# A change to a kernel

A Trainium2 kernel in raw Bass. Each change is traced through the code before it is run; then its result is given, and at the end why.

## The inputs

From the reference program:

~~~python
D_MODEL = 1024
BATCH = 1
SEQ = 256
DEPTH = 2
CHUNK = 64
QBLOCK = 128
HEAD_DIM = 64
N_GROUPS = 4
GROUP_HEADS = D_MODEL // (N_GROUPS * HEAD_DIM)
GROUP_WIDTH = GROUP_HEADS * HEAD_DIM
D_MIX = N_GROUPS * GROUP_WIDTH
IDX_HEADS = 8
IDX_DIM = 32
TOPK_MAX = 256
T5_BUCKETS = 32
T5_MAX_DIST = 128
Q_LORA = 192
KV_LORA = 128
MLA_NOPE = HEAD_DIM
MLA_ROPE = HEAD_DIM // 2
MLA_V = HEAD_DIM
ROPE_THETA = 10000.0
LEFT_CHUNKS = 8
MAX_REL = 256
N_EXPERTS = 64
TOP_K = 8
D_EXPERT = D_MODEL // 4
D_SHARED = D_EXPERT
ROUTED_SCALE = 2.5
ALPHA = (2 * DEPTH) ** 0.25
BETA = (8 * DEPTH) ** -0.25
LN_EPS = 1e-5
RMS_EPS = 1e-6
IN_SIZES = (3 * GROUP_WIDTH, GROUP_HEADS, 3 * GROUP_WIDTH, IDX_HEADS * IDX_DIM, IDX_DIM, IDX_HEADS,
            Q_LORA, KV_LORA, MLA_ROPE, 3 * GROUP_WIDTH)
IN_SPLITS = tuple(int(v) for v in np.cumsum(IN_SIZES)[:-1])
D_IN = sum(IN_SIZES)
kernel_name = 'hybrid_fox_dsa_mla_chunkband_moe_deepnorm'
_drawn_inputs = setup_inputs
def setup_inputs(seed: int = 0) -> dict:
    key = jax.random.key(seed)
    ks = jax.random.split(key, 20)
    def nrm(k, shape, scale):
        return jax.random.normal(k, shape, jnp.float32) * scale
    return {
        'x': nrm(ks[0], (BATCH, SEQ, D_MODEL), 1.0),
        'w_in': nrm(ks[1], (DEPTH, D_MODEL, D_IN), D_MODEL ** -0.5),
        'b_forget': jax.random.uniform(ks[2], (DEPTH, GROUP_HEADS), jnp.float32, 1.0, 4.0),
        'mla_q_norm': 1.0 + nrm(ks[3], (DEPTH, Q_LORA), 0.02),
        'mla_kv_norm': 1.0 + nrm(ks[4], (DEPTH, KV_LORA), 0.02),
        'w_mla_uq': nrm(ks[5], (DEPTH, Q_LORA, GROUP_HEADS * (MLA_NOPE + MLA_ROPE)), Q_LORA ** -0.5),
        'w_mla_ukv': nrm(ks[6], (DEPTH, KV_LORA, GROUP_HEADS * (MLA_NOPE + MLA_V)), KV_LORA ** -0.5),
        't5_rel_bias': nrm(ks[7], (T5_BUCKETS, GROUP_HEADS), 0.5),
        'chunk_rel_bias': nrm(ks[8], (DEPTH, GROUP_HEADS, 2 * MAX_REL + 1), 0.5),
        'w_out': nrm(ks[9], (DEPTH, D_MIX, D_MODEL), BETA * D_MIX ** -0.5),
        'ln1_g': 1.0 + nrm(ks[10], (DEPTH, D_MODEL), 0.02),
        'ln1_b': nrm(ks[11], (DEPTH, D_MODEL), 0.02),
        'w_router': nrm(ks[12], (DEPTH, D_MODEL, N_EXPERTS), D_MODEL ** -0.5),
        'router_bias': nrm(ks[13], (DEPTH, N_EXPERTS), 0.01),
        'w_exp_gu': nrm(ks[14], (DEPTH, N_EXPERTS, D_MODEL, 2 * D_EXPERT), D_MODEL ** -0.5),
        'w_exp_down': nrm(ks[15], (DEPTH, N_EXPERTS, D_EXPERT, D_MODEL), BETA * D_EXPERT ** -0.5),
        'w_sh_gu': nrm(ks[16], (DEPTH, D_MODEL, 2 * D_SHARED), D_MODEL ** -0.5),
        'w_sh_down': nrm(ks[17], (DEPTH, D_SHARED, D_MODEL), BETA * D_SHARED ** -0.5),
        'ln2_g': 1.0 + nrm(ks[18], (DEPTH, D_MODEL), 0.02),
        'ln2_b': nrm(ks[19], (DEPTH, D_MODEL), 0.02),
    }
def setup_inputs(seed=0):
    import zlib
    import numpy as np
    out = dict(_drawn_inputs(seed))
    spreads = {}
    factors = {'mla_q_norm': 8.0, 'mla_kv_norm': 8.0}
    for name, (base, spread) in spreads.items():
        noise = np.random.default_rng([zlib.crc32(name.encode()), seed]).standard_normal(out[name].shape)
        drawn = base * np.exp(spread * noise) if base else spread * noise
        out[name] = __import__('jax').numpy.asarray(drawn.astype(out[name].dtype))
    for name, factor in factors.items():
        out[name] = (out[name] * factor).astype(out[name].dtype)
    return out
~~~

## The kernel

This version passes the check below. Parts that the changes do not touch are left out, as marked.

~~~python
from contextlib import ExitStack
import concourse.bass as bass
from concourse import mybir
F32 = mybir.dt.float32
F32R = mybir.dt.float32r
I32 = mybir.dt.int32
U32 = mybir.dt.uint32
U8 = mybir.dt.uint8
ALU = mybir.AluOpType
ACT = mybir.ActivationFunctionType
AX_X = mybir.AxisListType.X
P = 128
# ... lines 13 to 18 left out
def build(nc, x, w_in, b_forget, mla_q_norm, mla_kv_norm, w_mla_uq, w_mla_ukv, t5_rel_bias,
          chunk_rel_bias, w_out, ln1_g, ln1_b, w_router, router_bias, w_exp_gu, w_exp_down,
          w_sh_gu, w_sh_down, ln2_g, ln2_b, rope_tab, t5_onehot, ones_row, out):
    _, SEQ, D = x.shape
    DEPTH = w_in.shape[0]
    NE, FF = w_exp_gu.shape[1], w_exp_down.shape[2]
    NT = SEQ // P
    KC = D // P
    FC = FF // P
    NH = b_forget.shape[1]
    HD = D // 4 // NH
# ... lines 30 to 38 left out
    assert (NT, KC, FC, NH, HD, GW) == (2, 8, 2, 4, 64, 256)
# ... lines 40 to 49 left out
    NOUT = D // 256
    NPRE = NIN + NOUT
# ... lines 52 to 54 left out
    RING = 6
    SLOT_F = KC * (256 + NH)
    TOPK = 8
    NIT = NE // 4
    HALF = P // 2
    U12 = 3 * 4
    SH = 3
    NEXT = NPRE + 2
    def slot(k):
# ... lines 64 to 76 stand in the diff
    ctx = ExitStack()
    with ctx:
        at = [nc.sbuf_base + (-nc.sbuf_base) % 64]
        def sb(name, shape, dt=F32, where=None):
            cur = at if where is None else where
            size = 4
            for n in shape[1:]:
                size *= n
            t = nc.alloc_sbuf_tensor_at(name, shape, dt, offset=cur[0])
            cur[0] += size + (-size) % 32
            return t
        def sem(name):
            return ctx.enter_context(nc.semaphore(name))
        x_tok = sb("x_tok", [P, NT, D])
        x_hi = sb("x_hi", [P, KC, SEQ], F32R)
        x_lo = sb("x_lo", [P, KC, SEQ], F32R)
        t5_bias = sb("t5_bias", [P, 2, 2, SEQ])
        ln_g = sb("ln_g", [P, D])
        ln_b = sb("ln_b", [P, D])
# ... lines 96 to 111 left out
        silu = sb("silu", [P, FC, SEQ])
        gated = sb("gated", [P, FC, SEQ])
# ... lines 114 to 116 left out
        w_hi_odd = sb("w_hi_odd", [P, KC * (256 + NH)], F32R, where=rope_base)
        a_hi = sb("a_hi", [P, FC, SEQ], F32R)
        a_lo = sb("a_lo", [P, FC, SEQ], F32R)
# ... lines 120 to 136 left out
        raw_r = sb("raw_r", [P, RING, SLOT_F], F32R, where=list(at))
        raw = sb("raw", [P, RING, SLOT_F])
        shared_base = at[0]
        UNIT_F = 4 * 2 * FF
        KB8 = UNIT_F * 4
        shared_end = shared_base + 12 * KB8
        w_hi = [sb(f"w_hi{i}", [P, UNIT_F], F32R, where=[shared_base + o * KB8]) for i, o in enumerate((0, 1, 3))]
        mo = [shared_base + 4 * KB8]
        xg_b = sb("xg_b", [P, D], where=mo)
        xg_c = sb("xg_c", [P, D], where=mo)
        xb_hi = sb("xb_hi", [P, KC, P], F32R, where=mo)
        xb_lo = sb("xb_lo", [P, KC, P], F32R, where=mo)
        xc = sb("xc", [P, KC, P], where=mo)
        at_b_hi = sb("at_b_hi", [P, FC, P], F32R, where=mo)
        at_b_lo = sb("at_b_lo", [P, FC, P], F32R, where=mo)
        at_c = sb("at_c", [P, FC, P], where=mo)
        o_c = sb("o_c", [P, D], where=list(mo))
        o_hi = sb("o_hi", [P, D], F32R, where=mo)
        o_lo = sb("o_lo", [P, D], F32R, where=mo)
# ... lines 156 to 176 left out
        count_t = sb("count_t", [NE, SEQ], where=mo)
        key_row = sb("key_row", [NE, NE], where=mo)
        key_col = sb("key_col", [NE, 1], where=mo)
        rank = sb("rank", [NE, 1], where=mo)
# ... lines 181 to 186 stand in the diff
        assert shared_end <= nc.sbuf_usable_end, (shared_end, nc.sbuf_usable_end)
        w = [shared_base]
        w2 = [shared_base + KC * 2 * FF * 4]
        w_hi_even = sb("w_hi_even", [P, KC * 256], F32R, where=list(w2))
        x_t = sb("x_t", [P, KC, SEQ], where=w2)
        mixed_hi = sb("mixed_hi", [P, KC, SEQ], F32R, where=w2)
        mq_tok = sb("mq_tok", [P, NT, NH, MQ], where=list(w))
# ... lines 194 to 197 left out
        assert w[0] <= shared_base + KC * 2 * FF * 4
# ... lines 199 to 203 left out
        w_hi_out = sb("w_hi_out", [P, 2, KC * 256], F32R, where=list(w))
        out_end = w[0] + 2 * KC * 256 * 4
# ... lines 206 to 209 left out
        setup_base = list(w)
# ... lines 211 to 230 left out
        lw = list(w)
# ... lines 232 to 236 left out
        mixed_lo = sb("mixed_lo", [P, KC, SEQ], F32R, where=w)
# ... lines 238 to 244 left out
        x_rows = nc.dram_tensor("x_by_token", (SEQ + 1, D), F32, kind="Internal").ap()
        TABLE = SEQ + 1 + P
        added_rows = nc.dram_tensor("sums_by_token", (2 * TABLE, D), F32, kind="Internal").ap()
# ... lines 248 to 250 left out
        x_loaded = sem("x_loaded")
        consts_loaded = sem("consts_loaded")
        pool_step = sem("pool_step")
        consts_built = sem("consts_built")
        t5_ps = sem("t5_ps")
# ... lines 256 to 262 stand in the diff
        first_hi_done = sem("first_hi_done")
        ln2_loaded = sem("ln2_loaded")
        PARAMS = 13
        PER = {}
        START = {}
        def layer_sem(name, n, start=0):
            s = sem(name)
            PER[s], START[s] = n, start
            return s
        split_done = layer_sem("split_done", SH - 1 + 6 * NIT)
        hi_done = layer_sem("hi_done", SH + 6 * NIT)
        unit_used = layer_sem("unit_used", SH + U12 * NIT, RING)
# ... lines 275 to 328 left out
        pool_turn = sem("pool_turn")
        order_turn = sem("order_turn")
        rank_turn = sem("rank_turn")
# ... lines 332 to 379 left out
        zeros_ready = sem("zeros_ready")
        spare_row_stored = sem("spare_row_stored")
# ... lines 382 to 390 left out
        x_next = layer_sem("x_next", NT, NT)
        x_stored = sem("x_stored")
        def done(layer, s, k):
            return layer * PER[s] + k + START[s]
        def unit_loaded(layer, k, extra=0):
# ... lines 396 to 403 stand in the diff
            return done(layer, s, it * 6 + (PER[s] - 6 * NIT + CAST[j] + 1))
        def read(sp, layer, k):
            if k < NIN:
                sp.wait_ge(job_ps, done(layer, job_ps, LAST_JOB[k] + 1))
            else:
                sp.wait_ge(outproj_ps, done(layer, outproj_ps, k - NIN + 2))
        def w_in_unit(layer, k):
            c0, n = UNITS[k]
            return w_in[layer, :, c0:c0 + n].rearrange("(p c) n -> p c n", c=KC)
        def in_slot(k, n, ring=raw):
            return ring[:, slot(k), 0:KC * n].rearrange("p (c n) -> p c n", c=KC)
        def width(k):
            return UNITS[k][1] if k < NIN else 256
        def high_part(k):
            flat = w_hi_out[:, k % 2] if k in (NIN, NIN + 1) else w_hi_odd if k % 2 else w_hi_even
            return flat[:, 0:KC * width(k)].rearrange("p (c n) -> p c n", c=KC)
# ... lines 420 to 427 stand in the diff
            gu3 = gu.rearrange("(p c) n -> p c n", c=KC)
            return [gu3[:, 0:4, :], gu3[:, 4:8, :], down.rearrange("(p c) n -> p c n", c=FC)]
        def features(f):
            first = FF * (f // FC) + f % FC
            return slice(first, FF * (f // FC + 1), FC)
# ... lines 433 to 435 left out
        def plan(g, t):
            return [(name, tile) for name, _, tile in PLAN].index((g, t))
# ... lines 438 to 445 left out
        def _(sp):
            for t in range(NT):
                sp.dma_start(x_tok[:, t, :], x[0, t * P:(t + 1) * P, :]).then_inc(x_loaded, 16)
            sp.dma_start(rope_cs[:], rope_tab.rearrange("(t p) a r -> p t a r", p=P)).then_inc(consts_loaded, 16)
            for layer in range(DEPTH):
                for k in range(NEXT):
                    if k == RING:
                        sp.wait_ge(x_next, done(layer, x_next, 0))
                        sp.wait_ge(t5_stored, 16)
# ... lines 455 to 461 stand in the diff
                        n = UNITS[k][1]
                        sp.dma_start(in_slot(k, n), w_in_unit(layer, k)).then_inc(raw_loaded[slot(k)], 16)
                    elif k < NPRE:
                        c0 = 256 * (k - NIN)
                        sp.dma_start(in_slot(k, 256),
                                     w_out[layer, :, c0:c0 + 256].rearrange("(c p) n -> p c n", p=P))\
                            .then_inc(raw_loaded[slot(k)], 16)
                    else:
                        u = k - NPRE
                        sp.dma_start(piece_slot(slot(k), u), expert_sources(w_sh_gu[layer], w_sh_down[layer])[u])\
                            .then_inc(raw_loaded[slot(k)], 16)
                sp.wait_ge(outproj_ps, done(layer, outproj_ps, 2))
                sp.dma_start(sh_down[:].rearrange("p (c n) -> p c n", c=FC),
                             expert_sources(w_sh_gu[layer], w_sh_down[layer])[2]).then_inc(sh_down_loaded, 16)
                sp.wait_ge(x_mid, done(layer, x_mid, NT))
                sp.dma_start(ln_g[:], ln2_g[layer].partition_broadcast(P)).then_inc(ln2_loaded, 16)
                sp.dma_start(ln_b[:], ln2_b[layer].partition_broadcast(P)).then_inc(ln2_loaded, 16)
                def ranked_expert(it, c):
# ... lines 480 to 487 stand in the diff
                def load_rows_bc(it):
                    sp.dma_start(row_b[:], place_dram[it * 4 + 1].partition_broadcast(P)).then_inc(row_b_loaded, 16)
                    sp.dma_start(row_c[0:HALF], place_dram[it * 4 + 2].partition_broadcast(HALF)).then_inc(row_c_loaded, 16)
                    sp.dma_start(row_c[HALF:P], place_dram[it * 4 + 3].partition_broadcast(HALF)).then_inc(row_c_loaded, 16)
                sp.wait_ge(order_ready, done(layer, order_ready, 1))
                sp.sem_inc(order_turn, 1)
                expert = {}
                for j in range(RING):
                    if CLASS[j] not in expert:
                        expert[CLASS[j]] = ranked_expert(0, CLASS[j])
                    if j < 4:
                        read(sp, layer, NEXT + j - RING)
                    else:
                        sp.wait_ge(unit_used, done(layer, unit_used, j - 3))
                    load_piece(0, j, expert)
                    if j == A0:
                        sp.wait_ge(ranked_stored, done(layer, ranked_stored, 32))
# ... lines 505 to 514 stand in the diff
                            sp.sem_inc(order_turn, 1)
                            load_rows_bc(it + 1)
# ... lines 517 to 526 stand in the diff
                            sp.sem_inc(order_turn, 1)
                            load_row_a(it + 1)
                second_half(NIT - 1, False)
            for t in range(NT):
                sp.wait_ge(x_next, done(DEPTH - 1, x_next, t + 1))
                sp.dma_start(out[0, t * P:(t + 1) * P, :], x_tok[:, t, :]).then_inc(x_stored, 16)
            sp.wait_ge(x_stored, 16 * NT)
        @prog.gpsimd
        def _(pool):
# ... lines 536 to 569 left out
            pool.sem_inc(o_b_free, START[o_b_free])
            pool.sem_inc(o_c_free, START[o_c_free])
            pool.wait_ge(zeros_ready, 1)
            pool.dma_start(x_rows[SEQ].rearrange("(p n) -> p n", n=P), zeros[0:D // P, :].bitcast(F32)).then_inc(spare_row_stored, 16)
            for table in range(2):
                row = table * TABLE + SEQ + 1
                pool.dma_start(added_rows[row:row + P, :].rearrange("p (c n) -> p c n", n=P),
                               zeros[:].bitcast(F32).unsqueeze(1).to_broadcast([P, KC, P])).then_inc(spare_row_stored, 16)
# ... lines 578 to 580 left out
            for layer in range(DEPTH):
                def split_lo(k, before):
                    for half in range(2):
                        full, hi, lo = half_of(k, half)
                        pool.wait_ge(w_hi_ready, done(layer, w_hi_ready, before + half + 1))
                        pool.tensor_tensor(lo, full, hi, ALU.subtract).then_inc(w_lo_ready, 1)
                if layer == 0:
                    pool.wait_ge(w_lo_ready, 2)
                    pool.sem_inc(pool_turn, 1)
                else:
                    s, n = unit_loaded(layer, 0)
                    pool.wait_ge(s, n)
                    pool.sem_inc(pool_turn, 1)
                    for half in range(2):
# ... lines 595 to 597 left out
                        pool.tensor_tensor(lo, full, hi, ALU.subtract).then_inc(w_lo_ready, 1)
                for n, k in enumerate(SPLIT[1:]):
                    split_lo(k, 2 * n)
                for row in (0, P, TABLE, TABLE + P):
                    pool.dma_start(added_rows[row:row + P, :].rearrange("p (c n) -> p c n", n=P),
                                   zeros[:].bitcast(F32).unsqueeze(1).to_broadcast([P, KC, P])).then_inc(sums_cleared, 16)
                pool.wait_ge(hi_done, done(layer, hi_done, 2))
                pool.tensor_tensor(raw_r[:, slot(NPRE + 1), 0:UNIT_F], raw[:, slot(NPRE + 1), 0:UNIT_F], w_hi[1][:], ALU.subtract)\
                    .then_inc(shared_lo1_done, 1)
                for t in range(NT):
                    pool.wait_ge(x_mid, done(layer, x_mid, t + 1))
                    pool.sem_inc(pool_turn, 1)
                    pool.dma_start(x_rows[t * P:(t + 1) * P, :], x_tok[:, t, :]).then_inc(x_rows_stored, 16)
                pool.wait_ge(x_rows_stored, done(layer, x_rows_stored, 16 * NT))
                pool.sem_inc(pool_turn, 1)
                pool.wait_ge(sums_cleared, done(layer, sums_cleared, 32 * NT))
                pool.sem_inc(pool_turn, 1)
                def gather(it, first=False):
                    pool.wait_ge(token_ready, done(layer, token_ready, it + 1))
                    pool.sem_inc(pool_turn, 1)
# ... lines 618 to 621 left out
                    if first:
                        pool.wait_ge(ranked_stored, done(layer, ranked_stored, 32))
                        pool.sem_inc(pool_turn, 1)
# ... lines 625 to 628 left out
                with pool.Fori(0, NIT - 1) as it:
                    gather(it + 1)
                    pool.wait_ge(o_b_ready, done(layer, o_b_ready, it + 1))
                    pool.sem_inc(pool_turn, 1)
# ... lines 633 to 635 left out
                    pool.sem_inc(o_b_free, 1)
                    pool.wait_ge(c_out_hi_sb, done(layer, c_out_hi_sb, it * 2 + 2))
                    pool.sem_inc(pool_turn, 1)
# ... lines 639 to 641 left out
                    pool.sem_inc(o_c_free, 1)
                for t in range(NT):
                    pool.dma_start(added[:, t, :], added_rows[t * P:(t + 1) * P, :]).then_inc(sums_loaded, 16)
                pool.wait_ge(xb_ps, done(layer, xb_ps, NIT))
                pool.sem_inc(pool_turn, 1)
                pool.dma_start(xg_b[:], added_rows[TABLE:TABLE + P, :]).then_inc(sums_loaded, 16)
                pool.wait_ge(xc_ps, done(layer, xc_ps, NIT))
                pool.sem_inc(pool_turn, 1)
                pool.dma_start(xg_c[:], added_rows[TABLE + P:TABLE + 2 * P, :]).then_inc(sums_loaded, 16)
                pool.wait_ge(sums_loaded, done(layer, sums_loaded, 32 * NT))
                pool.sem_inc(pool_turn, 1)
        @prog.tensor
        def _(pe):
            for s in (unit_used, b_t_ps):
                pe.sem_inc(s, START[s])
# ... lines 657 to 667 left out
            def three(o, layer, k, token, feature, n, transposed, first):
                wh, wl = high_part(k), in_slot(k, width(k), raw_r)
                for c in range(KC):
                    if first and c % 4 == 0:
                        pe.wait_ge(w_lo_ready, done(layer, w_lo_ready, 2 * SPLIT.index(k) + c // 4 + 1))
# ... lines 673 to 697 left out
            for layer in range(DEPTH):
# ... lines 699 to 802 left out
                def out_part(t, chunks, units, first=False, final=False):
                    for u in units:
                        if t == 0 and first:
                            pe.wait_ge(w_lo_ready, done(layer, w_lo_ready, 2 * SPLIT.index(NIN + u) + 2))
# ... lines 807 to 889 left out
                def shared_gate_up(f, units=range(2)):
                    for u in units:
# ... lines 892 to 895 left out
                        if f == 2 * FC - 1:
                            last.then_inc(unit_used, 1)
# ... lines 898 to 928 left out
                for c in range(KC):
                    pe.wait_ge(xt2_sb, done(layer, xt2_sb, c // 2 + 1))
                    nc.tensor.matmul(o, hi_slot(c // 4, c // 4)[:, c % 4, features(0)], x_lo[:, c, :], start=False, stop=(c == KC - 1),
                                     skip_group_check=True)
                pe.wait_ge(x_t_sb, done(layer, x_t_sb, 1))
                for t in range(NT):
                    for c in range(KC):
                        last = nc.tensor.matmul(ps[:, 2, t * NE:(t + 1) * NE], x_t[:, c, t * P:(t + 1) * P],
                                                w_rt[:, c, :], start=(c == 0), stop=(c == KC - 1))
# ... lines 938 to 966 left out
                pe.sem_inc(rank_turn, 1)
                nc.tensor.matmul(ps[0:NE, 2, :], perm[:], both, start=True, stop=True).then_inc(ranked_ps, 1)
                pe.wait_ge(a_ready, done(layer, a_ready, 1))
                pe.wait_ge(split_done, done(layer, split_done, SH - 1))
                for t in range(NT):
                    last = dense_down(t, hi_slot(2, 2), sh_down_r[:].rearrange("p (c n) -> p c n", c=FC), begin=True)
                last.then_inc(unit_used, 1)
                pe.wait_ge(xg_b_loaded, done(layer, xg_b_loaded, 16))
                pe.wait_ge(ranked_sb, done(layer, ranked_sb, 1))
                gathered_t(xg_b, 2, xb_ps)
# ... lines 977 to 983 stand in the diff
                        pe.wait_ge(split_done, cast(layer, split_done, it, j))
                        hi, lo = weights(j)
                        for i in range(4):
                            c = 4 * u + i
                            for k, (a, b) in enumerate(((xb_hi, hi), (xb_lo, hi), (xb_hi, lo))):
                                last = nc.tensor.matmul(ps[:, 2, :], a[:, c, :], b[:, i, :], start=(c == 0 and k == 0),
                                                        stop=(c == KC - 1 and k == 2))
                        last.then_inc(unit_used, 1)
                    def dense_piece(u, j):
                        pe.wait_ge(split_done, cast(layer, split_done, it, j))
                        hi, lo = weights(j)
                        for f in range(2 * FC):
                            last = dense_gate_up(f, range(4 * u, 4 * u + 4), u, hi, lo, f % 2 == 0 and u == 0, u == 1)
                        last.then_inc(unit_used, 1)
                    pe.wait_ge(xc_sb, done(layer, xc_sb, it + 1))
                    dense_piece(0, A0)
                    pe.wait_ge(b_ready, done(layer, b_ready, it + 1))
                    for c in range(FC):
                        last = nc.tensor.transpose(ps[:, 2, c * P:(c + 1) * P], a_b[:, features(c)], ident[:])
                    last.then_inc(b_t_ps, 1)
                    def pair_piece(u, pair):
                        for j in pair:
                            pe.wait_ge(*piece_loaded(layer, it, j))
                        for i in range(4):
# ... lines 1008 to 1014 stand in the diff
                    dense_piece(1, A1)
                    pair_piece(1, (C11, C21))
                    pe.wait_ge(silu_a_done, done(layer, silu_a_done, it + 2))
                    pe.wait_ge(up_read, done(layer, up_read, it + 1))
                    pe.wait_ge(b_t_sb, done(layer, b_t_sb, it + 1))
                    pe.wait_ge(split_done, cast(layer, split_done, it, BD))
                    hi, lo = weights(BD)
                    for half in range(2):
                        for c in range(FC):
                            for k, (a, b) in enumerate(((at_b_hi, hi), (at_b_lo, hi), (at_b_hi, lo))):
                                last = nc.tensor.matmul(ps[:, half, :], a[:, c, :], b[:, c, half * 512:(half + 1) * 512],
                                                        start=(c == 0 and k == 0), stop=(c == FC - 1 and k == 2))
                        last.then_inc((b_half_ps, unit_used)[half], 1)
                    pe.wait_ge(c_ready, done(layer, c_ready, it + 1))
                    for c in range(FC):
                        last = nc.tensor.transpose(ps[:, 2, c * P:(c + 1) * P], a_c[:, features(c)], ident[:])
                    last.then_inc(c_t_ps, 1)
                    pe.wait_ge(split_done, cast(layer, split_done, it, AD))
                    pe.wait_ge(a_ready, done(layer, a_ready, it + 2))
                    if not final:
                        dense_down(0, *weights(AD))
                    pe.wait_ge(c_t_sb, done(layer, c_t_sb, it + 1))
                    for j in (C1D, C2D):
                        pe.wait_ge(*piece_loaded(layer, it, j))
                    for half in range(2):
# ... lines 1040 to 1046 stand in the diff
                        if half == 0:
                            last.then_inc(c_half_ps, 1)
                    if final:
                        pe.wait_ge(place_b_ready, done(layer, place_b_ready, 1))
                        pe.wait_ge(b_out_sb, done(layer, b_out_sb, 2))
# ... lines 1052 to 1054 left out
                        dense_down(0, *weights(AD))
# ... lines 1056 to 1058 left out
                        for half in range(2):
                            last = dense_down(1, *weights(AD), (half,))
                            if half == 1:
                                last.then_inc(unit_used, 1)
                            scatter(place_c, 1, (half,)).then_inc(moe_done, 1)
                    else:
# ... lines 1065 to 1067 left out
                        dense_down(1, *weights(AD)).then_inc(unit_used, 1)
# ... lines 1069 to 1076 left out
        def _(act):
            act.dma_start(t5_hot[:], t5_onehot).then_inc(t5_loaded, 16)
            act.dma_start(t5_w[:], t5_rel_bias).then_inc(t5_loaded, 16)
            for layer in range(DEPTH):
                def split_pre(k, halves=range(2)):
                    s, n = unit_loaded(layer, k)
                    act.wait_ge(s, n)
                    for half in halves:
                        full, hi, _ = half_of(k, half)
                        nc.scalar.copy(hi, full).then_inc(w_hi_ready, 1)
                if layer == 0:
                    s, n = unit_loaded(0, 0)
                    act.wait_ge(s, n)
                    for half in range(2):
                        full, hi, _ = half_of(0, half)
                        nc.scalar.copy(hi, full).then_inc(first_hi_done, 1)
                for b in range(4):
                    act.wait_ge(xt_ps, done(layer, xt_ps, b + 1))
                    nc.scalar.copy(x_hi[:, 2 * b:2 * b + 2, :].rearrange("p c t -> p (c t)"), ps[:, b, :]).then_inc(xt_hi_sb, 1)
                if layer == 0:
                    act.wait_ge(t5_ps, 1)
                    nc.scalar.copy(t5_row[:], ps[0:NH, 6, 0:HANKEL]).then_inc(t5_sb, 1)
# ... lines 1099 to 1102 left out
                REL = chunk_rel_bias.shape[2]
                first = REL // 2 - (P - 1)
# ... lines 1105 to 1149 left out
                def column_job(j, dst, scale=None):
                    o = bank(j)
                    if scale is None:
                        nc.scalar.copy(dst.rearrange("p a t -> p (a t)"), o).then_inc(job_sb, 1)
                    else:
                        nc.scalar.mul(dst.rearrange("p a t -> p (a t)"), o, scale).then_inc(job_sb, 1)
                def shared_hi(u):
# ... lines 1157 to 1162 left out
                    nc.scalar.copy(w_hi[u][:], src).then_inc(hi_done, 1)
# ... lines 1164 to 1167 left out
                nc.scalar.copy(ik_rows[:], o[:, :, 0:IDM].unsqueeze(2).to_broadcast([P, NT, 4, IDM])).then_inc(ik_rows_sb, 1)
                split_pre(3)
                nc.scalar.mul(iw[:], o[:, :, IDM:IDM + IH], float(IH ** -0.5 * IDM ** -0.5))
                nc.scalar.copy(cq_tok[:], o[:, :, IDM + IH:IDM + IH + QL]).then_inc(job_sb, 1)
                act.wait_ge(ik_ps, done(layer, ik_ps, 1))
                nc.scalar.copy(ik_t[:], ps[:, 4, 0:SEQ]).then_inc(ik_sb, 1)
# ... lines 1174 to 1178 left out
                nc.scalar.copy(ckv_tok[:], o).then_inc(job_sb, 1)
# ... lines 1180 to 1186 left out
                for t in range(NT):
# ... lines 1188 to 1191 left out
                    nc.scalar.copy(f_tok[:, t, :], o[:, GW:GW + NH]).then_inc(job_sb, 1)
# ... lines 1193 to 1220 left out
                nc.scalar.copy(v_tok["mla"][:].rearrange("p t n -> p (t n)"), ps[:, 2, :]).then_inc(mla_v_sb, 1)
# ... lines 1222 to 1276 left out
                for b in range(4):
                    act.wait_ge(xt2_ps, done(layer, xt2_ps, b + 1))
                    nc.scalar.copy(x_hi[:, 2 * b:2 * b + 2, :].rearrange("p c t -> p (c t)"), ps[:, 4 + b, :]).then_inc(x_hi_sb, 1)
                for b in range(4):
                    act.wait_ge(xt2_sb, done(layer, xt2_sb, b + 1))
                    last = nc.scalar.copy(x_t[:, 2 * b:2 * b + 2, :].rearrange("p c t -> p (c t)"), ps[:, 4 + b, :])
# ... lines 1283 to 1291 left out
                for t in range(NT):
                    last = nc.scalar.copy(mask_t[:, t * P:(t + 1) * P], ps[t * NE:(t + 1) * NE, 2, SEQ:SEQ + P])
# ... lines 1294 to 1297 left out
                for t in range(NT):
                    last = nc.scalar.copy(by_expert[:, 0, t * P:(t + 1) * P], ps[t * NE:(t + 1) * NE, 3, SEQ:SEQ + P])
                last.then_inc(gates_t_sb, 1)
                act.wait_ge(first_rows_ps, done(layer, first_rows_ps, 1))
                nc.scalar.copy(row_b[:], ps[:, 3, 0:SEQ])
                nc.scalar.copy(row_c[:], ps[:, 2, 0:SEQ]).then_inc(first_rows_sb, 1)
                act.wait_ge(ranked_ps, done(layer, ranked_ps, 1))
                nc.scalar.copy(ranked[:], ps[0:NE, 2, 0:SEQ])
                nc.scalar.copy(ranked_place[:], ps[0:NE, 2, SEQ:2 * SEQ]).then_inc(ranked_sb, 1)
                act.wait_ge(ranked_sb, done(layer, ranked_sb, 1))
                act.dma_start(ranked_dram[0:NE * SEQ].rearrange("(r t) a -> r (t a)", t=SEQ), ranked[:]).then_inc(ranked_stored, 16)
# ... lines 1309 to 1315 stand in the diff
                        nc.scalar.copy(xb_hi[:, 4 * half:4 * half + 4, :].rearrange("p c s -> p (c s)"), ps[:, bank + half, :])\
                            .then_inc(xb_hi_sb, 1)
                def gathered_c(it, bank):
                    act.wait_ge(xc_ps, done(layer, xc_ps, it + 1))
                    for half in range(2):
                        last = nc.scalar.copy(xc[:, 4 * half:4 * half + 4, :].rearrange("p c s -> p (c s)"), ps[:, bank + half, :])
                    last.then_inc(xc_sb, 1)
                high(0, B0)
                high(0, B1)
                gathered_b(0, 2)
                act.wait_ge(unit_used, done(layer, unit_used, SH))
                gathered_c(0, 0)
                high(0, A0)
                def step(it, final):
                    act.wait_ge(unit_used, used(layer, it, B1))
                    act.wait_ge(b_ready, done(layer, b_ready, it))
                    nc.scalar.activation(silu_b[:], ps[:, 2, 0:FF], ACT.Silu).then_inc(silu_b_done, 1)
                    high(it, A1)
                    act.wait_ge(b_t_ps, done(layer, b_t_ps, it + 1))
                    nc.scalar.copy(at_b_hi[:].rearrange("p c s -> p (c s)"), ps[:, 2, 0:FF]).then_inc(b_t_hi_sb, 1)
                    high(it, BD)
                    act.wait_ge(unit_used, used(layer, it, A1))
                    silu_dense(it + 1)
                    high(it, AD)
                    act.wait_ge(unit_used, used(layer, it, C21))
# ... lines 1341 to 1344 left out
                    if final:
                        nc.scalar.copy(o_hi[:, 0:512], ps[:, 0, :]).then_inc(b_out_hi_sb, 1)
                        act.wait_ge(unit_used, used(layer, it, BD))
                        nc.scalar.copy(o_hi[:, 512:D], ps[:, 1, :]).then_inc(b_out_hi_sb, 1)
                    else:
                        act.wait_ge(o_b_free, done(layer, o_b_free, it))
                        nc.scalar.copy(o_b[:, 0:512], ps[:, 0, :])
                        act.wait_ge(unit_used, used(layer, it, BD))
                        nc.scalar.copy(o_b[:, 512:D], ps[:, 1, :]).then_inc(o_b_ready, 1)
                    act.wait_ge(c_t_ps, done(layer, c_t_ps, it + 1))
                    nc.scalar.copy(at_c[:].rearrange("p c s -> p (c s)"), ps[:, 2, 0:FF]).then_inc(c_t_sb, 1)
                    if not final:
                        high(it + 1, B0)
# ... lines 1358 to 1361 left out
                    nc.scalar.copy(o[:, 0:512], ps[:, 2, :]).then_inc(c_out_hi_sb, 1)
                    act.wait_ge(unit_used, used(layer, it, C2D))
                    nc.scalar.copy(o[:, 512:D], ps[:, 3, :]).then_inc(c_out_hi_sb, 1)
                    if not final:
                        gathered_b(it + 1, 0)
                        high(it + 1, B1)
                        act.wait_ge(unit_used, used(layer, it, AD))
# ... lines 1369 to 1377 left out
        def _(dve):
            for s in (a_ready, b_ready, c_ready, x_next):
                dve.sem_inc(s, START[s])
# ... lines 1381 to 1398 left out
            for half in range(2):
                full, hi, lo = half_of(0, half)
                dve.wait_ge(first_hi_done, half + 1)
                nc.vector.tensor_tensor(lo, full, hi, ALU.subtract).then_inc(w_lo_ready, 1)
            dve.wait_ge(consts_built, 6)
            for layer in range(DEPTH):
# ... lines 1405 to 1456 left out
                nc.vector.tensor_tensor_scan(decay[:], f_abs[:], f_neg[:], 0.0, ALU.add, ALU.subtract).then_inc(decay_ready, 1)
# ... lines 1458 to 1520 left out
                def mixed_low(g, t):
# ... lines 1522 to 1524 left out
                    nc.vector.tensor_tensor(mixed_lo[part], ps[:, PV_BANK + i % 2, 0:2 * P].rearrange("p (a q) -> p a q", a=2),
                                            mixed_hi[part], ALU.subtract).then_inc(mixed_lo_sb, 1)
                def shared_lo(u):
                    dve.wait_ge(hi_done, done(layer, hi_done, u + 1))
                    s = slot(NPRE + u)
                    full, lo = (raw[:, s, 0:UNIT_F], raw_r[:, s, 0:UNIT_F]) if u < 2 else (sh_down[:], sh_down_r[:])
                    nc.vector.tensor_tensor(lo, full, w_hi[u][:], ALU.subtract).then_inc(split_done, 1)
# ... lines 1532 to 1618 left out
                def dense_gated(n):
# ... lines 1620 to 1622 left out
                    nc.vector.tensor_tensor(a_lo[:], gated[:], a_hi[:], ALU.subtract).then_inc(a_ready, 1)
                up = ps[:, 1, :].rearrange("p (c t) -> p c t", c=FC)
                nc.vector.tensor_copy(gate_base[:], first_gate[:])
                dve.wait_ge(first_rows_sb, done(layer, first_rows_sb, 1))
                tokens()
                dve.wait_ge(silu_a_done, done(layer, silu_a_done, 1))
                dve.wait_ge(unit_used, done(layer, unit_used, 2))
                nc.vector.tensor_tensor(gated[:], up, silu[:], ALU.mult)
# ... lines 1631 to 1638 stand in the diff
                        dve.wait_ge(xb_hi_sb, done(layer, xb_hi_sb, it * 2 + (half + 1)))
                        part = xb_lo[:, 4 * half:4 * half + 4, :].rearrange("p c s -> p (c s)")
                        nc.vector.tensor_tensor(part, ps[:, bank + half, :],
                                                xb_hi[:, 4 * half:4 * half + 4, :].rearrange("p c s -> p (c s)"), ALU.subtract)\
                            .then_inc(xb_lo_sb, 1)
                low(0, B0)
                low(0, B1)
                gathered_lo(0, 2)
                low(0, A0)
                def out_row(index, i, base):
                    nc.vector.tensor_scalar(spare[:, i:i + 1], token[:, i:i + 1], 0.0, slot_col[:, 0:1], ALU.is_equal, ALU.mult)
                    dve.drain()
                    nc.vector.scalar_tensor_tensor(index[:], spare[:, i:i + 1], base, token[:, i:i + 1], ALU.add, ALU.add)
                def out_lo(ready, sb_done, n, bank):
                    for half in range(2):
                        part = slice(half * 512, (half + 1) * 512)
                        dve.wait_ge(ready, done(layer, ready, n + (half + 1)))
                        nc.vector.tensor_tensor(o_lo[:, part], ps[:, bank + half, :], o_hi[:, part], ALU.subtract)\
                            .then_inc(sb_done, 1)
                def step(it, final):
# ... lines 1659 to 1672 left out
                    low(it, A1)
                    dve.wait_ge(b_t_hi_sb, done(layer, b_t_hi_sb, it + 1))
                    nc.vector.tensor_tensor(at_b_lo[:].rearrange("p c s -> p (c s)"), ps[:, 2, 0:FF],
                                            at_b_hi[:].rearrange("p c s -> p (c s)"), ALU.subtract).then_inc(b_t_sb, 1)
# ... lines 1677 to 1683 left out
                    low(it, BD)
                    dve.wait_ge(row_a_loaded, done(layer, row_a_loaded, it * 16 + 16))
                    dve.wait_ge(unit_used, used(layer, it, A1))
# ... lines 1687 to 1729 left out
    half = buckets // 2
# ... lines 1731 to 1755 left out
~~~

## The check

Each version is built for the chip and then run in the instruction-level simulator with its race detector on. The run must end, and the outputs must be finite and agree with the reference within bounds. A version can fail by a data race, a semaphore race, a deadlock, NaN or inf, wrong values, a read of memory that it has not written, or a refusal by the build. The simulator fills memory that was never written with NaN and refuses most reads of bytes that still belong to an earlier tile.

## Change 1, to the kernel above

~~~diff
--- before.py
+++ after.py
@@ -64,13 +64,16 @@
         return k % RING
     def fills(k):
         return sum(slot(j) == slot(k) for j in range(k))
-    LAST_USES = (0, 1, 2, 4, 5, 3)
-    PER_SLOT = [fills(NEXT + s) + 2 * NIT for s in range(RING)]
+    OWN = RING
+    LAST_USES = (0, 1, 2, 3, 4, 0)
+    PER_STEP = [2, 2, 2, 2, 2, 1, 1]
+    PER_SLOT = [(fills(NEXT + s) if s < OWN else 0) + PER_STEP[s] * NIT for s in range(RING + 1)]
     assert slot(NEXT) == 0
     assert SEQ * TOPK // (NIT + 1) <= P and SEQ * TOPK // (2 * NIT + 1) <= HALF
     B0, B1, A0, C10, C20, A1, C11, C21, BD, AD, C1D, C2D = range(U12)
     CLASS = [1, 1, 0, 2, 3, 0, 2, 3, 1, 0, 2, 3]
     PIECE = [0, 1, 0, 0, 0, 1, 1, 1, 2, 2, 2, 2]
+    PLACE = [0, 1, 2, 3, 4, 5, 0, 1, 2, OWN, 3, 4]
     USED = [B0, B1, A0, C10, C20, A1, C11, C21, BD, C1D, C2D, AD]
     CAST = {B0: 0, B1: 1, A0: 2, A1: 3, BD: 4, AD: 5}
     NJOBS, STEPS = 13, 8
@@ -181,6 +184,7 @@
         perm = sb("perm", [NE, NE], where=mo)
         o_b = sb("o_b", [P, D], where=list(mo))
         sh_down = sb("sh_down", [P, UNIT_F], where=list(mo))
+        own_raw = sb("own_raw", [P, UNIT_F], where=list(mo))
         sh_down_r = sb("sh_down_r", [P, UNIT_F], F32R, where=mo)
         added = sb("added", [P, NT, D], where=mo)
         assert mo[0] <= nc.sbuf_usable_end, (mo[0], nc.sbuf_usable_end)
@@ -256,7 +260,7 @@
         t5_sb = sem("t5_sb")
         t5_stored = sem("t5_stored")
         t5_loaded = sem("t5_loaded")
-        raw_loaded = [sem(f"raw_loaded{s}") for s in range(RING)]
+        raw_loaded = [sem(f"raw_loaded{s}") for s in range(RING + 1)]
         params_loaded = sem("params_loaded")
         sh_down_loaded = sem("sh_down_loaded")
         shared_lo1_done = sem("shared_lo1_done")
@@ -396,8 +400,9 @@
             s = slot(k)
             return raw_loaded[s], layer * (16 * PER_SLOT[s]) + extra + 16 * (fills(k) + 1)
         def piece_loaded(layer, it, j):
-            s = j % RING
-            return raw_loaded[s], layer * (16 * PER_SLOT[s]) + it * 32 + 16 * (fills(NEXT + s) + j // RING + 1)
+            s = PLACE[j]
+            first = PER_SLOT[s] - PER_STEP[s] * NIT
+            return raw_loaded[s], layer * (16 * PER_SLOT[s]) + it * (16 * PER_STEP[s]) + 16 * (first + PLACE[:j].count(s) + 1)
         def used(layer, it, j):
             return done(layer, unit_used, it * U12 + (SH + USED.index(j) + 1))
         def cast(layer, s, it, j):
@@ -420,8 +425,12 @@
         def half_of(k, half):
             chunks = slice(4 * half, 4 * half + 4)
             return [v[:, chunks, :] for v in (in_slot(k, width(k)), high_part(k), in_slot(k, width(k), raw_r))]
+        def flat_slot(s, ring=raw):
+            if s == OWN:
+                return (own_raw if ring is raw else sh_down_r)[:]
+            return ring[:, s, 0:UNIT_F]
         def piece_slot(s, piece, ring=raw):
-            return ring[:, s, 0:UNIT_F].rearrange("p (c n) -> p c n", c=4 if piece < 2 else FC)
+            return flat_slot(s, ring).rearrange("p (c n) -> p c n", c=4 if piece < 2 else FC)
         def hi_slot(n, piece):
             return w_hi[n % 3][:].rearrange("p (c n) -> p c n", c=4 if piece < 2 else FC)
         def expert_sources(gu, down):
@@ -455,7 +464,7 @@
                         sp.dma_start(t5_hankel[:], bass.AP(t5_dram.tensor, 0, [[1, P], [HANKEL, NH], [1, SEQ]]))\
                             .then_inc(params_loaded, 16)
                     if k < RING:
-                        sp.wait_ge(unit_used, done(layer, unit_used, LAST_USES.index(slot(k)) - RING + 1))
+                        sp.wait_ge(unit_used, done(layer, unit_used, LAST_USES[slot(k)] - RING + 1))
                     else:
                         read(sp, layer, k - RING)
                     if k < NIN:
@@ -480,8 +489,8 @@
                     return sp.value_load(order[0:1, bass.ds(it * 4 + c, 1)], min_val=0, max_val=NE - 1)
                 def load_piece(it, j, expert):
                     e = expert[CLASS[j]]
-                    sp.dma_start(piece_slot(j % RING, PIECE[j]), expert_sources(w_exp_gu[layer, e], w_exp_down[layer, e])[PIECE[j]])\
-                        .then_inc(raw_loaded[j % RING], 16)
+                    sp.dma_start(piece_slot(PLACE[j], PIECE[j]), expert_sources(w_exp_gu[layer, e], w_exp_down[layer, e])[PIECE[j]])\
+                        .then_inc(raw_loaded[PLACE[j]], 16)
                 gate_rows = ranked_dram.rearrange("(r t) a -> r (t a)", t=SEQ)
                 def load_row_a(it):
                     sp.dma_start(row_a[:], gate_rows[it * 4].partition_broadcast(P)).then_inc(row_a_loaded, 16)
@@ -505,10 +514,13 @@
                         load_row_a(0)
                 def second_half(it, more):
                     expert = {}
-                    for j in range(RING, U12):
+                    for j, held in ((C11, B0), (C21, B1), (AD, None), (BD, A0), (C1D, C10), (C2D, C20)):
                         if CLASS[j] not in expert:
                             expert[CLASS[j]] = ranked_expert(it, CLASS[j])
-                        sp.wait_ge(unit_used, used(layer, it, j - RING))
+                        if j == AD:
+                            sp.wait_ge(unit_used, done(layer, unit_used, it * U12 + SH))
+                        else:
+                            sp.wait_ge(unit_used, used(layer, it, held))
                         load_piece(it, j, expert)
                         if j == C11 and more:
                             sp.wait_ge(token_ready, done(layer, token_ready, it + 1))
@@ -517,10 +529,10 @@
                 with sp.Fori(0, NIT - 1) as it:
                     second_half(it, True)
                     expert = {}
-                    for j in LAST_USES:
+                    for j, held in ((A1, A1), (B0, C11), (B1, C21), (A0, BD), (C10, C1D), (C20, C2D)):
                         if CLASS[j] not in expert:
                             expert[CLASS[j]] = ranked_expert(it + 1, CLASS[j])
-                        sp.wait_ge(unit_used, used(layer, it, j + RING))
+                        sp.wait_ge(unit_used, used(layer, it, held))
                         load_piece(it + 1, j, expert)
                         if j == A0:
                             sp.wait_ge(a_ready, done(layer, a_ready, it + 2))
@@ -977,7 +989,7 @@
                 pe.wait_ge(xg_c_loaded, done(layer, xg_c_loaded, 16))
                 gathered_t(xg_c, 0, xc_ps)
                 def weights(j):
-                    return hi_slot(CAST[j], PIECE[j]), piece_slot(j % RING, PIECE[j], raw_r)
+                    return hi_slot(CAST[j], PIECE[j]), piece_slot(PLACE[j], PIECE[j], raw_r)
                 def step(it, final):
                     for u, j in enumerate((B0, B1)):
                         pe.wait_ge(xb_lo_sb, done(layer, xb_lo_sb, it * 2 + (u + 1)))
@@ -1008,7 +1020,7 @@
                             c = 4 * u + i
                             for h, j in enumerate(pair):
                                 last = nc.tensor.matmul(ps[HALF * h:HALF * (h + 1), 3, :], xc[:, c, HALF * h:HALF * (h + 1)],
-                                                        piece_slot(j % RING, u)[:, i, :], start=(c == 0), stop=(c == KC - 1))
+                                                        piece_slot(PLACE[j], u)[:, i, :], start=(c == 0), stop=(c == KC - 1))
                                 if i == 3:
                                     last.then_inc(unit_used, 1)
                     pair_piece(0, (C10, C20))
@@ -1040,7 +1052,7 @@
                         for c in range(FC):
                             for h, j in enumerate((C1D, C2D)):
                                 last = nc.tensor.matmul(ps[HALF * h:HALF * (h + 1), 2 + half, :], at_c[:, c, HALF * h:HALF * (h + 1)],
-                                                        piece_slot(j % RING, 2)[:, c, half * 512:(half + 1) * 512],
+                                                        piece_slot(PLACE[j], 2)[:, c, half * 512:(half + 1) * 512],
                                                         start=(c == 0), stop=(c == FC - 1))
                                 if half == 1 and c == FC - 1:
                                     last.then_inc(unit_used, 1)
@@ -1309,7 +1321,7 @@
                 act.dma_start(place_dram, ranked_place[:]).then_inc(ranked_stored, 16)
                 def high(it, j):
                     act.wait_ge(*piece_loaded(layer, it, j))
-                    nc.scalar.copy(w_hi[CAST[j] % 3][:], raw[:, j % RING, 0:UNIT_F]).then_inc(hi_done, 1)
+                    nc.scalar.copy(w_hi[CAST[j] % 3][:], flat_slot(PLACE[j])).then_inc(hi_done, 1)
                 def gathered_b(it, bank):
                     act.wait_ge(xb_ps, done(layer, xb_ps, it + 1))
                     for half in range(2):
@@ -1631,8 +1643,8 @@
                 dense_gated(0)
                 def low(it, j):
                     dve.wait_ge(hi_done, cast(layer, hi_done, it, j))
-                    s = j % RING
-                    nc.vector.tensor_tensor(raw_r[:, s, 0:UNIT_F], raw[:, s, 0:UNIT_F], w_hi[CAST[j] % 3][:], ALU.subtract)\
+                    s = PLACE[j]
+                    nc.vector.tensor_tensor(flat_slot(s, raw_r), flat_slot(s), w_hi[CAST[j] % 3][:], ALU.subtract)\
                         .then_inc(split_done, 1)
                 def gathered_lo(it, bank):
                     for half in range(2):
~~~

### Trace

1. Hunks in order.
- Constants: `OWN = 6`, `PER_STEP`, a seven-entry `PER_SLOT`, a per-slot `LAST_USES`, and `PLACE`, which replaces `j % RING`.
- Allocation: `own_raw`, [P, 2048] F32 at `list(mo)`.
- Semaphores: a seventh `raw_loaded`.
- `piece_loaded`: counts go by `PLACE` and `PER_STEP`.
- `flat_slot`/`piece_slot`: slot 6 maps to `own_raw` or `sh_down_r`.
- SP prologue: the `unit_used` wait is indexed by slot.
- `load_piece`: destination and semaphore go by `PLACE`.
- `second_half` order: C11, C21, AD, BD, C1D, C2D, with new waits.
- SP loop, next-step loads: A1, B0, B1, A0, C10, C20, with new waits.
- PE `weights`, `pair_piece` and the C down matmuls: slots by `PLACE`.
- ACT `high` and DVE `low`: `flat_slot`.

2. Slot counts. NIT = 64 // 4 = 16. `assert slot(NEXT) == 0` puts B0..A1 in slots 0..5, which agrees with `PLACE[0:6]`. C11, C21, BD, C1D and C2D take slots 0, 1, 2, 3 and 4, and AD takes slot 6. Slots 0..4 therefore get two loads per step, slots 5 and 6 one, as `PER_STEP` says. For AD, `first = 16 - 16 = 0`, so its target is 16·(it+1) per layer. BD's target in step 0 is 16·(fills+2), its second fill. For A1 it is 16·(fills+1+it). Layer 1 adds 16·`PER_SLOT[s]`. The counts agree with the issued DMAs.

3. Does the prologue of layer 1 free the right slots? `unit_used` has PER = 3 + 192 = 195 and START = 6. The wait is 195 + v − 5 + 6 = 196 + v. Layer 0's last step posts A1 at 195, C11 at 196, C21 at 197, BD at 198, C1D at 199, C2D at 200 and AD at 201. Slots 0..4 wait for 196..200, their last readers. Slot 5 waits for 196, one past A1. In layer 0 the values 1..5 are already covered by `pe.sem_inc(s, START[s])`.

4. Can the new load order deadlock? In step 0, C11 waits for B0 used, C21 for B1, AD for `it * 12 + 3` (shared units done), BD for A0, C1D for C10 and C2D for C20. PE uses those five in the order B0, B1, A0, C10, C20, and they need only pieces already loaded. Next-step A1 waits for A1(0), B0 for C11(0), and so on to C20 for C2D(0). Every load that PE needs for these is issued earlier on SP. In step 1, AD waits for 12 + 3, which is AD(0) used, the last entry of `USED`. That depends on nothing behind it on SP. No cycle appears in the printed waits, and step 15 runs `second_half(NIT - 1, False)` with the same ones.

5. Are the class lookups complete? `expert` is filled on first sight of each class: C11 gives 2, C21 gives 3, AD gives 0, BD gives 1. In the next-step loop A1 gives 0, B0 gives 1, C10 and C20 give 2 and 3. Each `load_piece` finds its key.

6. What lies at the address of `own_raw`? The allocator advances only the list it is given, and `list(mo)` is a fresh copy. After `perm`, the lines read `o_b = sb("o_b", [P, D], where=list(mo))`, `sh_down ... where=list(mo)`, `own_raw ... where=list(mo)`, `sh_down_r ... where=mo`. All four start at the same offset, X. `sh_down`, `own_raw` and `sh_down_r` cover X..X+8191 per partition. `o_b` covers X..X+4095. `added` starts after `sh_down_r`, so it is clear. No extra space is needed.

7. Is the alias with `sh_down` closed? The shared down lo is read by `dense_down(t, hi_slot(2, 2), sh_down_r...)`, and the last matmul increments `unit_used` to SH. AD(0) waits for exactly that value, so the load follows that read. The next layer's `sh_down` load waits for `done(layer, outproj_ps, 2)`, which lies behind all of layer 0's expert steps on PE. This alias holds.

8. Is the alias with `o_b` closed? Previously AD sat in ring slot 9 % 6 = 3, and nothing of the expert steps but `o_b` used X. Now each step holds AD there: the load, then `high(it, AD)` reading it on ACT, then `low(it, AD)` writing the low part in place through `sh_down_r`, then PE reading `weights(AD)`. In the same step, not final, ACT runs `nc.scalar.copy(o_b[:, 0:512], ps[:, 0, :])` and `nc.scalar.copy(o_b[:, 512:D], ps[:, 1, :])`.

9. Step 0 on ACT: `high(it, AD)`, the wait for used(C21), the wait on `o_b_free`, the first `o_b` copy, the wait for used(BD), the second copy. The hi copy on the same queue is ahead of the `o_b` copies. The low part is not safe. Between the engines, the printed producers that the copies need are the BD matmuls, which PE starts after `cast(layer, split_done, it, BD)`, value 5 of the step. AD's low part is value 6. PE reads AD only after BD, in `dense_down(0, *weights(AD))` behind `cast(layer, split_done, it, AD)`. No printed ACT wait asks for split_done 6 or used(AD) before the copies. Lines 1341-1344 are left out, but they cannot wait for used(AD) of this step: PE's second AD pass, `dense_down(1, ...)`, which posts it, lies behind `c_t_sb`, and ACT posts that only after both `o_b` copies.

10. The consequence follows from that order. ACT's copies overwrite floats 0..1023 of the 2048-float low part: chunk c = 0 of FC = 2, since a down piece is [P, 2, 1024]. `dense_down(1, ...)` reads them after `c_t_sb`, so it takes `o_b` values in place of weight residuals on every schedule. `dense_down(0, ...)` and DVE's `low(it, AD)` run with no printed ordering against the copies, so ACT's write and those accesses of the same SBUF bytes are concurrent. The engines have separate instruction streams that meet only through semaphores, as the Trainium skill says in its architecture overview.

11. A second unordered pair: step 1's AD load into X waits only for `unit_used` 12 + 3. Pool still has to take `o_b` of step 0 after `o_b_ready`, releasing it with `o_b_free`. SP never waits on `o_b_free`. Pool's lines 633-635 are left out, but the semaphore names bracket its use of `o_b`.

12. The remaining operands are legal by shape: `flat_slot` gives [P, 2048] for both views, and PE, ACT and DVE get SBUF operands as before. BD's load over slot 2 waits for A0 used, and C1D's over slot 3 for C10.

13. Weighing: counts, slots and SP order hold. The fault is `own_raw` lying on the live `o_b`. It is met in step 0 of layer 0 as unordered accesses of the same SBUF bytes by ACT, DVE and PE. Wrong values would follow, but a race detector should report the overlap first. The forecast is a data race.

Verdict before the run: it fails with a data race (chance of passing: 3 in 100).

### Result

The version read memory that it had not written, or went out of bounds.

~~~text
RuntimeError: Attempt to read data for sbuf tensor own_raw_137 (id: 94) accessed memory that's potentially conflicting with
  - o_b_135 (line 88, 
~~~

## Trying a fix

Steps 8 to 10 found it: own_raw, read in the message, overlaps o_b, written by ACT during AD's life. The message is cut after "line 88". The repair must separate both, including step 11's pair; o_b fits over added, which Pool loads only after its loop.

~~~diff
--- before.py
+++ after.py
@@ -183,8 +183,8 @@
         rank = sb("rank", [NE, 1], where=mo)
         perm = sb("perm", [NE, NE], where=mo)
-        o_b = sb("o_b", [P, D], where=list(mo))
         sh_down = sb("sh_down", [P, UNIT_F], where=list(mo))
         own_raw = sb("own_raw", [P, UNIT_F], where=list(mo))
         sh_down_r = sb("sh_down_r", [P, UNIT_F], F32R, where=mo)
+        o_b = sb("o_b", [P, D], where=list(mo))
         added = sb("added", [P, NT, D], where=mo)
         assert mo[0] <= nc.sbuf_usable_end, (mo[0], nc.sbuf_usable_end)
~~~

`o_b` now starts 8192 bytes later, clear of `own_raw` and `sh_down_r`, and inside the 8192 bytes of `added`, so no space is added. The final step writes `o_hi`, not `o_b`, and Pool loads `added` after its loop. The new risk is that the left-out lines 633-635 must finish reading `o_b` before `o_b_free`; they likely do. An attention tensor left out could also share those bytes, or a second fault could appear. Chance of passing: 77 in 100.

The patched version passed the check.

The run bears out that keeping `o_b` off `own_raw` and `sh_down_r` is enough here; it was not run on a chip. The patch cures the fault: it adds no wait, takes no more space and keeps the seventh slot. It gives up `o_b` being apart from `added`, so Pool's load of `added` must follow its last read of `o_b`. For that the forecast guessed at lines 633-635. The first `o_b` copy of the next layer must also follow the last read of `added`, and the readers of `added` stand in lines that are left out. For both orders, and for any left-out tensor on those bytes, the passing run is the only evidence. No other printed place needs mending.

## Why change 1 failed

The deciding rule comes from the check's own text: most reads of bytes that still belong to an earlier tile are refused. The message does not name the reader. DVE's `low(it, AD)` is likely, since ACT's `high(it, AD)` precedes the copies on its own queue.

Before the change AD lay in ring slot 3. Of the printed tensors, only `sh_down` and `sh_down_r` shared the offset of `o_b`, and their last reader, the shared down matmuls, comes before the expert steps.

A chip would be harmed (not run). `dense_down(1, *weights(AD))` follows `c_t_sb`, which ACT posts after the `o_b` copies. By then either the first half of the low part is spoilt, or `low` has computed it from `o_b` values.

The trace in hindsight. Steps 6 to 10 reach the overlap and the pair, ACT's `o_b` copies against DVE's `low(it, AD)`. The wrong step is 13: "a race detector should report the overlap first". It assumed that the detector speaks before the ownership check. The check's text says that the simulator "refuses most reads of bytes that still belong to an earlier tile", and `flat_slot(s)` reads `own_raw`. That points to a refused read as the failure.

Step 10 is also too strong where it says that `dense_down(1, ...)` "takes `o_b` values in place of weight residuals on every schedule". If `low` runs after the copies, it reads `o_b` as the raw weight and overwrites those bytes with the difference from `w_hi`. The result is wrong either way, but a copy ahead of `low` is the order that fits the message.

The second fault, in step 11, is gone in the patched version too: the next AD load goes to bytes apart from `o_b`. Recounting steps 2 and 3 gives the same slot and semaphore numbers.

To carry over. When a change adds a buffer at a copied allocation cursor such as `list(mo)`, list every tensor that shares any of its bytes, and check that the waits keep each one's uses apart from the buffer's life, from each load to the last read of it. In this simulator, an overwritten alias that is then read under its old name can be refused as a foreign tile's bytes before any race is reported.
